# Two-block network: RWKV, attention, gMLP and convolution, then modulated multi-branch layers

A Trainium2 kernel in Tile, and a series of changes to it. Each change is traced through the code, then its result is given.

Most weights arrive through `wload`: a sync-queue DMA fills a `wraw` tile, and `split` makes a high part `whi` and a residual `wlo`, so that each of their products is three matmuls accumulated in PSUM. `first_block` runs `mix0`, the projections, two `conv_ffn` calls and `gmlp`, and ends with a final `layer_norm` and `norm_half`; `second_block` then runs `layer` twice and `store`. Two `modulation` generators compute `modT[0]` and `modT[1]` piece by piece, and each `fill(n)` resumes them for `n` steps between other work (`fill(-1)` runs them to their end). PSUM banks come from four pools through `pmm`, `pss`, `pst` and `psf`. Tile orders every access by the tiles it touches and hands a slot on only when the earlier tile's last access is done.

## The inputs

The reference program's inputs, by name, type and shape:

~~~text
x: float32 [1, 256, 1024]
ab_w_in: float32 [1, 1024, 3328]
ab_shift_mu: float32 [1, 1792]
ab_w0: float32 [1, 512]
ab_w2: float32 [1, 64, 512]
ab_a0: float32 [1, 512]
ab_a2: float32 [1, 64, 512]
ab_g2: float32 [1, 128, 512]
ab_k_k: float32 [1, 512]
ab_k_a: float32 [1, 512]
ab_r_k: float32 [1, 8, 64]
ab_lnx_g: float32 [1, 512]
ab_lnx_b: float32 [1, 512]
ab_lam_q1: float32 [1, 64]
ab_lam_k1: float32 [1, 64]
ab_lam_q2: float32 [1, 64]
ab_lam_k2: float32 [1, 64]
ab_subln_g: float32 [1, 128]
ab_w_out: float32 [1, 1024, 1024]
c_w_in: float32 [1, 1024, 2048]
c_b_in: float32 [1, 2048]
c_ln_g: float32 [1, 1024]
c_ln_b: float32 [1, 1024]
c_w_s: float32 [1, 8, 128, 128]
c_b_s: float32 [1, 8, 128]
c_w_out: float32 [1, 1024, 1024]
ln1_g: float32 [2, 1024]
ln1_b: float32 [2, 1024]
ffn_w_up: float32 [2, 1024, 5632]
ffn_conv_w: float32 [2, 3, 2816]
ffn_conv_b: float32 [2, 2816]
ffn_w_down: float32 [2, 2816, 1024]
ln2_g: float32 [2, 1024]
ln2_b: float32 [2, 1024]
c_2: float32 [1, 1024]
ctx_2: float32 [1, 256, 1024]
c_ctx_2: float32 [1024]
w_mod_2: float32 [2, 1024, 6144]
b_mod_2: float32 [2, 6144]
norm1_g_2: float32 [2, 1024]
norm2_g_2: float32 [2, 1024]
w_in_2: float32 [2, 1024, 6912]
q_norm_g_2: float32 [2, 64]
k_norm_g_2: float32 [2, 64]
attn_sink_2: float32 [2, 8]
hgrn_lb_logits_2: float32 [2, 2, 512]
hgrn_norm_g_2: float32 [2, 128]
w_branch_2: float32 [2, 3, 512, 1024]
w_out_2: float32 [2, 1024, 1024]
w_ff1_2: float32 [2, 1024, 4096]
w_ff2_2: float32 [2, 4096, 1024]
~~~

## The kernel

This version passes the check below. Parts that the changes do not touch are left out, as marked.

~~~python
import math
from contextlib import ExitStack
import numpy as np
import concourse.bass as bass
import concourse.tile as tile
from concourse import mybir
F32 = mybir.dt.float32
F32R = mybir.dt.float32r
U8 = mybir.dt.uint8
AF = mybir.ActivationFunctionType
ALU = mybir.AluOpType
AX = mybir.AxisListType
PSUM = bass.MemoryType.PSUM
D = 1024
S = 256
KC = D // 128
D_FF = 2816
FC = D_FF // 128
FF_GROUPS = ((0, 8), (8, 8), (16, 6))
ALPHA = math.sqrt(2.0)
NEG = -1e30
QPERM = (0, 4, 1, 5, 2, 6, 3, 7)
DECAY_C = -0.5 * math.exp(-0.5)
COLS = (
# ... lines 25 to 34 left out
COL_AT = {}
# ... lines 36 to 39 left out
NCOLS = _o
ROWS = [("lnx_g", 512), ("lnx_b", 512), ("subln", 128), ("lam", 256)]
ROWS2 = [("qn0", 64), ("qn1", 64), ("kn0", 64), ("kn1", 64), ("sink0", 8), ("sink1", 8)]
ROWS3 = [("c_b_v", 1024), ("c_ln_g", 1024), ("c_ln_b", 1024)]
def _offs(rows):
    at, o = {}, 0
    for n, c in rows:
        at[n] = (o, c)
        o += c
    return at, o
ROW_AT, NROWS = _offs(ROWS)
ROW2_AT, NROWS2 = _offs(ROWS2)
ROW3_AT, NROWS3 = _offs(ROWS3)
def _pack_b(w):
    k, n = w.shape
    return np.ascontiguousarray(
        w.reshape(k // 128, 128, n // 128, 128).transpose(2, 1, 0, 3)
    ).reshape(n // 128, 128, k)
def _pack_a(w):
    k, n = w.shape
    return np.ascontiguousarray(
        w.reshape(k // 512, 4, 128, n // 256, 256).transpose(3, 0, 2, 1, 4)
    ).reshape(n // 256 * (k // 512), 128, 1024)
def _col(v):
    return np.asarray(v).reshape(-1, 128).T
# ... lines 65 to 190 left out
class Kern:
    def __init__(self, tc, A, out, es, upto=None, dbg=None):
# ... lines 193 to 196 left out
        mk = lambda n, b, **k: es.enter_context(tc.tile_pool(name=n, bufs=b, **k))
# ... lines 198 to 205 left out
        self.consts()
    def tt(self, out, a, b, op, eng=None):
        (eng or self.dve).tensor_tensor(out, a, b, op)
    def mul(self, out, a, b, eng=None):
        (eng or self.dve).tensor_tensor(out, a, b, ALU.mult)
    def add(self, out, a, b, eng=None):
        (eng or self.dve).tensor_tensor(out, a, b, ALU.add)
    def sub(self, out, a, b, eng=None):
        (eng or self.dve).tensor_tensor(out, a, b, ALU.subtract)
    def ts(self, out, a, s1, s2=None, op0=ALU.mult, op1=ALU.add, eng=None):
        if s2 is None:
            (eng or self.dve).tensor_scalar(out, a, s1, None, op0)
        else:
            (eng or self.dve).tensor_scalar(out, a, s1, s2, op0, op1)
    def stt(self, out, a, s, b, op0, op1):
        self.dve.scalar_tensor_tensor(out, a, s, b, op0, op1)
    def fn(self, out, a, f, bias=0.0, scale=1.0, **k):
        self.act.activation(out, a, f, bias=bias, scale=scale, **k)
    def psum(self, pool, name):
        return pool.tile([128, 512], F32, name=name, tag=pool.name if hasattr(pool, "name") else name)
    def pmm(self):
        return self.pm.tile([128, 512], F32, name="mm")
    def pss(self):
        return self.pS.tile([128, 512], F32, name="ss")
    def pst(self):
        return self.pT.tile([128, 512], F32, name="st")
    def psf(self):
        return self.pF.tile([128, 512], F32, name="sf")
    def col(self, name, i=0, n=1):
        o, c = COL_AT[name]
        return self.cols[:, o + i:o + i + n]
    def mm(self, out, lhsT, rhs, start=True, stop=True, **k):
        self.pe.matmul(out, lhsT, rhs, start=start, stop=stop, **k)
    def tr(self, out, in_):
        p = in_.shape[0]
        self.pe.transpose(out, in_, self.ident[:p, :p])
    def rsqrt(self, out, v, eps):
        if eps:
            self.pool.tensor_scalar(out, v, eps, None, ALU.add)
        self.pool.tensor_tensor(out, out, self.mhalf.to_broadcast(list(out.shape)), ALU.pow)
    def dump(self, name, ap):
        if name in self.dbg:
            self.nc.sync.dma_start(self.dbg[name], ap)
    def consts(self):
        nc, A, cp = self.nc, self.A, self.cp
        dq = nc.gpsimd
        def ld(name, src, shape, dt=F32, q=None):
            t = cp.tile(shape, dt, name=name)
            (q or dq).dma_start(t, src)
            return t
# ... lines 256 to 260 left out
        self.mhalf = cp.tile([128, 1], F32, name="mhalf")
        self.pool.memset(self.mhalf, -0.5)
        self.ones = cp.tile([128, 128], F32, name="ones")
        self.pool.memset(self.ones, 1.0)
        self.q4 = ld("q4", A["k_q4"], [128, 1])
    def wload(self, ap, n=1024):
        raw = self.wr.tile([128, 1024], F32, name="wraw")
        self.nc.sync.dma_start(raw[:, :n], ap)
        hi = self.wh.tile([128, 1024], F32R, name="whi")
        lo = self.wl.tile([128, 1024], F32R, name="wlo")
        self.split(hi[:, :n], lo[:, :n], raw[:, :n])
        return hi, lo
    def split(self, hi, lo, src):
        self.act.copy(hi, src)
        self.sub(lo, src, hi.bitcast(F32))
    def w_stat(self, out, hi, lo, xh, xl, nk, start=True, stop=True, k0=0):
        for k in range(nk):
            wh, wl = hi[:, k * 128:(k + 1) * 128], lo[:, k * 128:(k + 1) * 128]
            a, b = xh[:, k0 + k], xl[:, k0 + k]
            self.mm(out, wh, a, start=start and k == 0, stop=False)
            self.mm(out, wh, b, start=False, stop=False)
            self.mm(out, wl, a, start=False, stop=stop and k == nk - 1)
    def w_stat_steps(self, out, hi, lo, xh, xl, nk):
        for k in range(0, nk, 2):
            self.w_stat(out, hi[:, k * 128:], lo[:, k * 128:], xh, xl, 2, k == 0, k == nk - 2, k)
            yield
    def w_stat_k(self, items, xh, xl, nk=KC):
        for k in range(nk):
            for out, hi, lo, first in items:
                wh, wl = hi[:, k * 128:(k + 1) * 128], lo[:, k * 128:(k + 1) * 128]
                a, b = xh[:, k], xl[:, k]
                self.mm(out, wh, a, start=first and k == 0, stop=False, skip_group_check=True)
                self.mm(out, wh, b, start=False, stop=False, skip_group_check=True)
                self.mm(out, wl, a, start=False, stop=k == nk - 1, skip_group_check=True)
# ... lines 295 to 302 left out
    def nat_gemm(self, w, cb, xh, xl, toks, nh=2):
        banks = [self.pmm() for _ in range(len(toks) // 2)]
        outs = [banks[i // 2][:, (i % 2) * 256:(i % 2) * 256 + 256] for i in range(len(toks))]
        for h in range(nh):
            hi, lo = self.wload(w[cb * nh + h])
            self.w_mov(outs, hi, lo, xh, xl, 4, 256, toks, h == 0, h == nh - 1, k0=4 * h)
        return [b.rearrange("p (t c) -> p t c", t=2) for b in banks]
    def first_block(self):
        tc, nc, A = self.tc, self.nc, self.A
        with ExitStack() as es:
            mk = lambda n, b: es.enter_context(tc.tile_pool(name=n, bufs=b))
            self.fx = mk("fx", 1)
            fz = mk("fz", 1)
            self.lp = fz
            z = fz.tile([128, 2 * D], F32, name="z")
            xh = self.fx.tile([128, KC, S], F32R, name="xh")
            xl = self.fx.tile([128, KC, S], F32R, name="xl")
            with tc.tile_pool(name="xt", bufs=1) as xp:
                xraw = xp.tile([128, KC * S], F32, name="xraw")
                for i in range(4):
                    c = slice(i * 512, i * 512 + 512)
                    nc.sync.dma_start(xraw[:, c], A["xT"][:, c])
                    self.split(xh.rearrange("p k t -> p (k t)")[:, c],
                               xl.rearrange("p k t -> p (k t)")[:, c], xraw[:, c])
            yh, yl = self.mix0(xh, xl)
            nc.gpsimd.dma_start(z, A["x"])
            self.lr = mk("lnr", 1)
            rows = self.norm_rows(0)
            self.nat_out(A["w_ab_out"], yh, yl, z)
            xh, xl = self.layer_norm(z, "ln1", 0, rows)
            rows = self.conv_ffn(0, xh, xl, z, lambda: self.norm_rows(1))
            xh, xl = self.layer_norm(z, "ln2", 0, rows)
            yh, yl = self.gmlp(xh, xl)
            rows = self.norm_rows(2)
            self.nat_out(A["w_c_out"], yh, yl, z, 0)
            xh, xl = self.layer_norm(z, "ln1", 1, rows)
            self.conv_ffn(1, xh, xl, z, self.second_setup)
            with self.norm_pool() as ap:
                self.layer_norm(z, "ln2", 1, None, ap)
                self.norm_half(ap, 0, 1, 0)
    def norm_rows(self, i):
        rows = self.lr.tile([128, 2, D], F32, name="lrow")
        self.nc.sync.dma_start(rows.rearrange("p a c -> p (a c)"),
                                 self.A["lnrows"][i:i + 1].partition_broadcast(128))
        return rows
    def nat_out(self, w, yh, yl, z, early=1):
        load = lambda cb, h: self.wload(w[cb * 2 + h])
        banks = [self.pmm() for _ in range(3)]
        outs = lambda b: [b[:, 0:256], b[:, 256:512]]
        for first, h in ((True, early), (False, 1 - early)):
            for cb in range(3):
                self.w_mov(outs(banks[cb]), *load(cb, h), yh, yl, 4, 256, (0, 1), first, not first, k0=4 * h)
                if not first:
                    self.z_add(z, cb, banks[cb], ALPHA)
        self.last_block(z, yh, yl, [(*load(3, h), 4, 4 * h) for h in range(2)], ALPHA)
    def z_add(self, z, cb, ps, scale):
        zs = z.rearrange("p (t c) -> p t c", t=2)[:, :, cb * 256:(cb + 1) * 256]
        self.stt(zs, zs, scale, ps.rearrange("p (t c) -> p t c", t=2), ALU.mult, ALU.add)
    def last_block(self, z, yh, yl, tiles, scale=1.0):
        banks = [self.pmm(), self.pmm()]
        for i, (hi, lo, nk, k0) in enumerate(tiles):
            for t in range(2):
                self.w_mov([banks[t][:, 0:256]], hi, lo, yh, yl, nk, 256, (t,), i == 0, i == len(tiles) - 1, k0=k0)
        for t in range(2):
            zs = z[:, t * D + 768:t * D + 1024]
            self.stt(zs, zs, scale, banks[t][:, 0:256], ALU.mult, ALU.add)
    def layer_norm(self, z, nm, l, rows, final=None):
        lp = self.lp
        zv = z.rearrange("p (t g c) -> p t g c", t=2, g=4)
        if final:
            self.ss_new()
            banks = [self.pmm() for _ in range(3)] + [self.pss()]
        else:
            banks = [self.pst(), self.pst(), self.pss(), self.pss()]
        for t in range(2):
            st = lp.tile([128, 4, 6], F32, name=f"st{t}")
            mv = lp.tile([128, 2], F32, name=f"mv{t}")
            rs = lp.tile([128, 1], F32, name=f"rs{t}")
            for g in range(4):
                self.dve.bn_stats(st[:, g], zv[:, t, g])
            self.dve.bn_aggr(mv, st)
            self.rsqrt(rs, mv[:, 1:2], 1e-5)
            for h in range(2):
# ... lines 386 to 390 left out
        if not final:
            xh = self.fx.tile([128, KC, S], F32R, name="xh")
            xl = self.fx.tile([128, KC, S], F32R, name="xl")
        for k in range(KC):
# ... lines 395 to 400 left out
            xf = lp.tile([128, S], F32, name="xf", bufs=3)
# ... lines 402 to 416 left out
    def conv_ffn(self, l, xh, xl, z, hook):
        A = self.A
        with ExitStack() as es:
            mk = lambda n, b: es.enter_context(self.tc.tile_pool(name=n, bufs=b))
            hp, gp = mk("ffh", 2), mk("ffg", 2)
            for c0, n in FF_GROUPS:
                hh = hp.tile([128, 8, S], F32R, name="hh")
                hl = hp.tile([128, 8, S], F32R, name="hl")
                for cp in range(n // 2):
                    banks = [self.pmm(), self.pmm()]
                    todo = [(v, j) for v in range(2) for j in range(2)]
                    load = lambda v, j: self.wload(A[f"w_up{l}"][2 * (c0 + 2 * cp + j) + v])
                    out = lambda v, j: banks[v][:, j * 256:(j + 1) * 256]
                    if c0 == 0 and cp == 0:
                        head, todo = todo[:3], todo[3:]
                        self.w_stat_k([(out(v, j), *load(v, j), j == 0) for v, j in head], xh, xl)
                    for v, j in todo:
                        self.w_stat(out(v, j), *load(v, j), xh, xl, KC)
                    gt = gp.tile([128, 2, S + 2], F32, name="gt")
                    self.pool.memset(gt[:, :, 0:2], 0.0)
                    self.act.copy(gt[:, :, 2:], banks[0].rearrange("p (j t) -> p j t", j=2))
                    cv = gp.tile([128, 2, S], F32, name="cv")
                    for j in range(2):
# ... lines 440 to 444 left out
                    th = gp.tile([128, 2, S], F32, name="th")
# ... lines 446 to 453 left out
                def down(cb, k0, nk):
                    if c0 < 16:
                        src = A[f"w_dn{l}"][(c0 // 8) * 8 + cb * 2 + k0 // 4]
                    else:
                        src = A[f"w_dt{l}"][cb][:, k0 * 256:(k0 + nk) * 256]
                    return (*self.wload(src, nk * 256), nk, k0)
# ... lines 460 to 469 left out
    def gmlp(self, xh, xl):
        A, nc = self.A, self.nc
        with ExitStack() as es:
            mk = lambda n, b: es.enter_context(self.tc.tile_pool(name=n, bufs=b))
            gp, rp = mk("gm", 1), mk("gr", 1)
            wst = gp.tile([128, 8, 128], F32, name="wst")
            nc.sync.dma_start(wst, A["w_s"].rearrange("p (g t) -> p g t", g=8))
            triu = gp.tile([128, 128], F32, name="triu")
            nc.sync.dma_start(triu, A["k_triu"])
            self.mul(wst, wst, triu.unsqueeze(1).to_broadcast([128, 8, 128]), self.pool)
            bs = gp.tile([1, 8, 128], F32, name="bs")
            nc.sync.dma_start(bs, A["b_s"].rearrange("p (g t) -> p g t", g=8))
            rows = gp.tile([128, NROWS3], F32, name="rows3")
            nc.sync.dma_start(rows, A["rows3"].partition_broadcast(128))
            bv, lg, lb = rows[:, :1024], rows[:, 1024:2048], rows[:, 2048:]
            v = gp.tile([128, 2, D], F32, name="v")
            uT = gp.tile([128, KC, S], F32, name="uT")
            half = lambda b, k: b[:, k % 2 * 256:k % 2 * 256 + 256]
            gelu_u = lambda b, k: self.fn(uT[:, k], half(b, k), AF.Gelu, bias=self.col("c_b_u", k))
            banks = [self.pmm(), self.pmm()]
            self.w_stat_k([(half(banks[k // 2], k), *self.wload(A["w_c_u"][k]), k % 2 == 0) for k in range(3)], xh, xl)
            for k in range(3):
                gelu_u(banks[k // 2], k)
            for cb in range(4):
                (ps,) = self.nat_gemm(A["w_c_v"], cb, xh, xl, (0, 1))
                sl = slice(cb * 256, cb * 256 + 256)
                self.add(v[:, :, sl], ps, bv[:, sl].unsqueeze(1).to_broadcast([128, 2, 256]))
                self.fn(v[:, :, sl], v[:, :, sl], AF.Gelu)
            st = rp.tile([128, 2, 2, 6], F32, name="st")
            mv = rp.tile([128, 2, 2], F32, name="mv")
            rs = rp.tile([128, 2], F32, name="rs")
# ... lines 501 to 518 left out
            yh = self.fx.tile([128, KC, S], F32R, name="xh")
            yl = self.fx.tile([128, KC, S], F32R, name="xl")
            for kp in range(4):
# ... lines 522 to 530 left out
                self.split(yh[:, sl], yl[:, sl], uT[:, sl])
        return yh, yl
    def shift_mix(self, pool, bank, chunks, tag):
        n = len(chunks)
        pr = pool.tile([128, 2, S + 1], F32, name="pr")
        self.pool.memset(pr[:, :, 0:1], 0.0)
        self.act.copy(pr[:, :n, 1:], bank.rearrange("p (j t) -> p j t", j=2)[:, :n])
        d = pool.tile([128, 2, S], F32, name="d")
        self.sub(d[:, :n], pr[:, :n, 0:S], pr[:, :n, 1:])
        xs = pool.tile([128, 2, S], F32, name=tag)
        for j, c in enumerate(chunks):
            self.stt(xs[:, j], d[:, j], self.col("mu", c), pr[:, j, 1:], ALU.mult, ALU.add)
        return xs
    def mix0(self, xh, xl):
        A, nc, tc = self.A, self.nc, self.tc
        with ExitStack() as es:
            mk = lambda n, b, e=es: e.enter_context(tc.tile_pool(name=n, bufs=b))
            wk = mk("wk", 1)
            rows = wk.tile([128, NROWS], F32, name="rows")
            nc.gpsimd.dma_start(rows, A["rows"].partition_broadcast(128))
            row = lambda n: rows[:, ROW_AT[n][0]:ROW_AT[n][0] + ROW_AT[n][1]]
            wmask = wk.tile([128, 512], F32, name="wmask")
            nc.gpsimd.dma_start(wmask, A["k_wmask"])
            wlev = wk.tile([128, 6, 128], F32, name="wlev")
            nc.gpsimd.dma_start(wlev, A["k_wlev"].rearrange("p (l t) -> p l t", l=6))
            rope = wk.tile([128, 2, 2, 8], F32, name="rope")
            nc.gpsimd.dma_start(rope, A["k_rope1"].rearrange("p (s t d) -> p s t d", s=2, t=2))
            self.ts(row("lnx_g"), row("lnx_g"), 8.0)
            reset = wk.tile([128, S], F32, name="reset")
            self.pool.memset(reset, 1.0)
            self.pool.memset(reset.rearrange("p (c t) -> p c t", t=64)[:, :, 0:1], 0.0)
            hc = wk.tile([128, 4, 4], F32, name="hc")
# ... lines 563 to 566 left out
            ar = wk.tile([128, 4, 2, 256], F32, name="ar")
            bt = wk.tile([128, 4, S], F32, name="bt")
            kt = wk.tile([128, 4, S], F32, name="kt")
            vn = wk.tile([128, 2, 512], F32, name="vn")
            bn = wk.tile([128, 2, 512], F32, name="bn")
            kn = wk.tile([128, 2, 512], F32, name="kn")
            gn = wk.tile([128, 2, 512], F32, name="gn")
            pend = wk.tile([128, 4, 4], F32, name="pend")
            bon = wk.tile([128, 2, 8], F32, name="bon")
            wr = A["w_rwkv"]
            def proj(chunks):
                ps = self.pmm()
                for j, c in enumerate(chunks):
                    hi, lo = self.wload(wr[c])
                    self.w_stat(ps[:, j * 256:(j + 1) * 256], hi, lo, xh, xl, KC)
                return ps
            df = mk("df", 1)
            qT = df.tile([128, 4, S], F32, name="qT")
            kT = df.tile([128, 4, S], F32, name="kT")
            vd = df.tile([128, 2, 512], F32, name="vd")
            with ExitStack() as es2:
                pp = mk("wp", 2, es2)
                p1 = mk("wp1", 1, es2)
                dp = self.diff_proj(df, mk("dq", 1, es2), xh, xl, rope, qT, kT, vd)
                wlora = p1.tile([128, 512], F32, name="wlora")
                nc.gpsimd.dma_start(wlora, A["w_lora"])
                wg2 = p1.tile([128, 512], F32, name="wg2")
                nc.gpsimd.dma_start(wg2, A["w_g2"])
                xsl = self.shift_mix(p1, proj((12, 13)), (12, 13), "xsl")
                lt = p1.tile([128, 2, S], F32, name="lt")
                self.fn(lt[0:64, 0], xsl[0:64, 0], AF.Tanh)
                self.fn(lt[:, 1], xsl[:, 1], AF.Tanh, scale=0.5)
                self.ts(lt[:, 1], lt[:, 1], 0.5, 0.5)
                for t in range(2):
                    ps = self.pst()
                    self.mm(ps, lt[:, 1, t * 128:(t + 1) * 128], wg2)
                    self.act.copy(gn[:, t], ps)
                for j in range(4):
                    kr = self.shift_mix(pp, proj((4 + j, j)), (4 + j, j), "kr")
                    k, r = kr[:, 0], kr[:, 1]
                    ps, pa = self.pss(), self.pss()
                    js = slice(j * 128, j * 128 + 128)
                    self.mm(ps[:, 0:256], wlora[0:64, js], lt[0:64, 0])
                    self.mm(pa[:, 0:256], wlora[64:128, js], xsl[64:128, 0])
                    thw = pp.tile([128, S], F32, name="thw")
                    tha = pp.tile([128, S], F32, name="tha")
# ... lines 613 to 615 left out
                    G = pp.tile([128, S], F32, name="G")
                    self.dve.tensor_tensor_scan(G, reset, thw, 0.0, ALU.mult, ALU.add)
                    P = pp.tile([128, 4, 65], F32, name="P")
                    self.pool.memset(P[:, :, 0:1], 1.0)
                    self.fn(P[:, :, 1:65], G.rearrange("p (c t) -> p c t", t=64), AF.Exp)
                    Pi = pp.tile([128, S], F32, name="Pi")
                    self.fn(Pi, G, AF.Exp, scale=-1.0)
                    self.pool.tensor_copy(pend[:, j], P[:, :, 64])
                    kk = pp.tile([128, S], F32, name="kk")
                    self.ts(kk, k, self.col("k_k", j))
                    sq = pp.tile([128, S], F32, name="sq")
                    self.fn(sq, kk, AF.Square)
                    ps = self.pss()
                    for t in range(2):
                        self.mm(ps[:, 2 * t:2 * t + 2], sq[:, t * 128:(t + 1) * 128], self.b2)
                    rk = pp.tile([128, 4], F32, name="rk")
                    self.ts(rk, ps[:, 0:4], 1e-24, op0=ALU.max)
                    self.rsqrt(rk, rk, 0.0)
                    rb = pp.tile([128, 4, 64], F32, name="rb")
                    self.pool.tensor_copy(rb, rk.unsqueeze(2).to_broadcast([128, 4, 64]))
                    ps = self.pss()
                    for t in range(2):
                        self.tr(ps[:, t * 128:(t + 1) * 128],
                                rb[:, 2 * t:2 * t + 2].rearrange("p e d -> p (e d)"))
                    self.stt(kk, kk, -1.0, ps[:, 0:256], ALU.mult, ALU.mult)
                    c4 = lambda ap: ap.rearrange("p (t c i) -> p t c i", t=2, c=2)
# ... lines 642 to 656 left out
                    for t in range(2):
                        self.mm(ps[:, 2 * t:2 * t + 2], pb[:, t * 128:(t + 1) * 128], self.b2)
                    self.dve.tensor_copy(bon[:, :, 2 * j:2 * j + 2],
                                         ps[:, 0:4].rearrange("p (t e) -> p t e", t=2))
                    ps = self.pss()
                    for i, src in enumerate((bt, kt)):
                        for t in range(2):
# ... lines 664 to 668 left out
                    next(dp, None)
                for j in range(0, 4, 2):
                    vs = self.shift_mix(pp, proj((8 + j, 9 + j)), (8 + j, 9 + j), "kr")
                    ps = self.pss()
                    for i in range(2):
                        for t in range(2):
# ... lines 675 to 683 left out
            self.yh = self.fx.tile([128, KC, S], F32R, name="xh")
            self.yl = self.fx.tile([128, KC, S], F32R, name="xl")
# ... lines 686 to 690 left out
    def wkv(self, es, side, ar, bt, kt, vn, bn, kn, gn, pend, bon, wmask, wlev, row):
        mk = lambda n, b: es.enter_context(self.tc.tile_pool(name=n, bufs=b))
        mp, qp = mk("wm", 16), mk("wq", 1)
        inv = ExitStack()
        tp = inv.enter_context(self.tc.tile_pool(name="wt", bufs=2))
        Ms = [[], []]
        Q = [[None, None], [None, None]]
        groups = [(t, g) for t in range(2) for g in range(2)]
        for t, g in groups:
            for h in range(4 * g, 4 * g + 4):
# ... lines 701 to 705 left out
                m = mp.tile([128, 4, 128], F32, name="M")
                self.mul(m.rearrange("p a b -> p (a b)"), ps, wmask)
                Ms[t].append(m)
            q = qp.tile([128, 4, 128], F32, name=f"Q{t}{g}")
# ... lines 710 to 713 left out
        for lev in range(1, 6):
            for t, g in groups:
                q = Q[t][g]
                N = tp.tile([128, 4, 128], F32, name="N", bufs=2)
# ... lines 718 to 722 left out
                T = tp.tile([128, 4, 128], F32, name="T", bufs=3)
# ... lines 724 to 727 left out
                Z = tp.tile([128, 4, 128], F32, name="Z", bufs=2)
# ... lines 729 to 739 left out
        for t in range(2):
# ... lines 741 to 743 left out
            X0 = cp.tile([128, 512], F32, name="X0")
            self.act.copy(X0, ps)
            X0s.append(X0)
            Us.append(cp.tile([128, 512], F32, name="U"))
        states = []
        def step(t, c):
# ... lines 750 to 772 left out
            sn = cp.tile([128, 4, 64], F32, name="S", bufs=4)
# ... lines 774 to 779 left out
        def y_mm(t):
            M, U = Ms[t], Us[t]
# ... lines 782 to 792 left out
        def y_norm(t, py):
            y = cp.tile([128, 512], F32, name="y")
            yv = y.rearrange("p (h v) -> p h v", h=8)
            b8 = lambda ap: ap.unsqueeze(2).to_broadcast([128, 8, 64])
            s8 = cp.tile([128, 8], F32, name="s8")
# ... lines 798 to 802 left out
            sq = cp.tile([128, 512], F32, name="sq")
# ... lines 804 to 809 left out
            bv = cp.tile([128, 512], F32, name="sq")
# ... lines 811 to 844 left out
    def diff_proj(self, df, dq, xh, xl, rope, qT, kT, vd):
        A = self.A
        for i, dst in ((0, qT), (1, kT)):
            n = dq.tile([128, 2, 512], F32, name="qn")
            for cb in range(2):
                (ps,) = self.nat_gemm(A["w_diff"], 2 * i + cb, xh, xl, (0, 1))
                self.act.mul(n[:, :, cb * 256:(cb + 1) * 256], ps, 0.125 if i == 0 else 1.0)
                if cb == 0:
                    yield
            nv = n.rearrange("p t (g d) -> p t g d", d=64)
            u1, u2 = nv[:, :, :, 0:8], nv[:, :, :, 8:16]
            cs = rope[:, 0].unsqueeze(2).to_broadcast([128, 2, 8, 8])
            sn = rope[:, 1].unsqueeze(2).to_broadcast([128, 2, 8, 8])
            tmp = dq.tile([128, 4, 2, 8, 8], F32, name="tmp")
            self.mul(tmp[:, 0], u1, cs)
            self.mul(tmp[:, 1], u2, sn)
            self.mul(tmp[:, 2], u1, sn)
            self.mul(tmp[:, 3], u2, cs)
            self.sub(u1, tmp[:, 0], tmp[:, 1])
            self.add(u2, tmp[:, 2], tmp[:, 3])
            for t in range(2):
                ps = self.pst()
                for h in range(4):
                    self.tr(ps[:, h * 128:(h + 1) * 128], n[:, t, h * 128:(h + 1) * 128])
                self.act.copy(dst[:, :, t * 128:(t + 1) * 128], ps.rearrange("p (h t) -> p h t", h=4))
            yield
        for cb in range(2):
            (ps,) = self.nat_gemm(A["w_diff"], 4 + cb, xh, xl, (0, 1))
            self.act.copy(vd[:, :, cb * 256:(cb + 1) * 256], ps)
            yield
    def diff_attn(self, es, qT, kT, vd, row):
        mk = lambda n, b: es.enter_context(self.tc.tile_pool(name=n, bufs=b))
        da, d1 = mk("da", 2), mk("d1", 1)
        lr = row("lam").rearrange("p (i d) -> p i d", d=64)
        lam = d1.tile([128, 2], F32, name="lam")
        lt = d1.tile([128, 2, 64], F32, name="ltmp")
# ... lines 881 to 883 left out
        nlam = d1.tile([128, 1], F32, name="nlam")
# ... lines 885 to 887 left out
        sg = d1.tile([128, 128], F32, name="sg")
        self.ts(sg, row("subln"), (1.0 - lam_init) * math.sqrt(128.0))
        def scores(t, h):
            nk = 128 * (t + 1)
            pv = [self.pss(), self.pss()]
            mx = da.tile([128, 2], F32, name="mx")
# ... lines 894 to 898 left out
            sm = da.tile([128, 2], F32, name="sm")
            E = da.tile([128, 2, S], F32, name="E")
# ... lines 901 to 904 left out
            at = da.tile([128, S], F32, name="at")
# ... lines 906 to 908 left out
        def values(t, h, at, po):
# ... lines 910 to 913 left out
            aT = da.tile([128, S], F32, name="aT")
# ... lines 915 to 918 left out
        def finish(t, po):
            o = da.tile([128, 4, 128], F32, name="o", bufs=1)
            ss = da.tile([128, 4], F32, name="ssq")
# ... lines 922 to 942 left out
    def modulation_setup(self):
        cp = self.cp
        c2 = cp.tile([128, KC, 2], F32, name="c2")
        t2 = cp.tile([128, KC, 2], F32, name="t2")
        self.pool.tensor_copy(c2[:, :, 0], self.col("c", 0, 8))
        self.pool.tensor_copy(c2[:, :, 1], self.col("c_ctx", 0, 8))
        self.fn(t2, c2, AF.Tanh, scale=0.5)
        self.ts(t2, t2, 0.5, 0.5)
        self.cs = cp.tile([128, KC, 32], F32, name="cs")
        self.pool.memset(self.cs, 0.0)
        self.mul(self.cs[:, :, 0:2], c2, t2)
        self.modT = [cp.tile([128, 48, 2], F32, name=f"mod{l}") for l in (0, 1)]
    def fill(self, n):
        while n and self.fillers:
            try:
                next(self.fillers[0])
                n -= 1
            except StopIteration:
                self.fillers.pop(0)
    def modulation(self, l, quads):
        for qd in quads:
            ps = self.psf()
            for k in range(KC):
                raws = []
                for i in range(2):
                    raw = self.wr.tile([128, 1024], F32, name="wraw")
                    self.nc.sync.dma_start(raw, self.A[f"w_mod{l}"][(qd * KC + k) * 2 + i])
                    raws.append(raw)
                for j in (2, 3, 0, 1):
                    self.mm(ps[32 * j:32 * j + 32], self.cs[:, k],
                            raws[j // 2][:, (j % 2) * 512:(j % 2) * 512 + 512],
                            start=k == 0, stop=k == KC - 1, skip_group_check=True)
                if k < KC - 1:
                    yield
            m4 = self.wr.tile([128, 1024], F32, name="wraw")[:, :512]
            self.act.copy(m4, ps)
            ps = self.psf()
            for i in range(4):
                self.mm(ps[:, 8 * i:8 * i + 8], m4[:, i * 128:(i + 1) * 128], self.sel)
            o = self.modT[l][:, qd * 16:qd * 16 + 16]
            self.add(o.rearrange("p (j i) s -> p j i s", j=4),
                     ps[:, 0:32].rearrange("p (i j s) -> p j i s", i=4, j=4),
                     self.col(f"b_mod{l}", qd * 16, 16).rearrange("p (j i) -> p j i", j=4).unsqueeze(3)
                     .to_broadcast([128, 4, 4, 2]))
            yield
    def second_setup(self):
        A, nc = self.A, self.nc
        mk = lambda n, b: self.es.enter_context(self.tc.tile_pool(name=n, bufs=b, side="right"))
        cp = mk("c2", 1)
        self.X = cp.tile([128, KC, 2 * S], F32, name="X")
        self.hh = cp.tile([128, KC, 2 * S], F32R, name="hh2")
        self.hl = cp.tile([128, KC, 2 * S], F32R, name="hl2")
        def ld(name, src, shape, dt=F32):
            t = cp.tile(shape, dt, name=name)
            nc.sync.dma_start(t, src)
            return t
# ... lines 999 to 1004 left out
        self.hmask = cp.tile([128, 7, 128], U8, name="hmask")
        with self.tc.tile_pool(name="hm", bufs=1, side="right") as hp:
            hm = hp.tile([128, 7, 128], F32, name="hm")
# ... lines 1008 to 1010 left out
        self.g1 = cp.tile([128, 2, KC, 2], F32, name="g1")
# ... lines 1012 to 1017 left out
    def lower_bounds(self, cp):
        l0, l1 = self.col("lb0", 0, 8), self.col("lb1", 0, 8)
        e = cp.tile([128, 2, 8], F32, name="lbe")
        m = cp.tile([128, 8], F32, name="lbm")
# ... lines 1022 to 1027 left out
        p = cp.tile([128, 2, 8], F32, name="lbp")
        self.mul(p, e, m.unsqueeze(1).to_broadcast([128, 2, 8]))
        lb = cp.tile([128, 2, 8], F32, name="lb")
# ... lines 1031 to 1033 left out
        co = cp.tile([128, 4, 2, 8], F32, name="lbc")
# ... lines 1035 to 1041 left out
    def norm_pool(self):
        return self.tc.tile_pool(name="an", bufs=2, side="right")
    def ss_new(self):
        self.ssb, self.ssq, self.ss_open = self.pst(), [], set()
    def ss_chunk(self, ap, k, s):
        sl = slice(s * S, s * S + S)
        sq = ap.tile([128, S], F32, name=f"sq{s}", bufs=4)
# ... lines 1049 to 1057 left out
    def norm_half(self, ap, l, n, s):
        mod, o, sl = self.modT[l], 24 * (n - 1), slice(s * S, s * S + S)
        A = ap.tile([128, KC], F32, name="A")
        self.stt(A, mod[:, o + 8:o + 16, s], 1.0, self.col(f"n{n}g{l}", 0, 8), ALU.add, ALU.mult)
        part = ap.tile([128, S], F32, name="part", bufs=1)
        self.act.copy(part, self.ssb[:, sl])
        ps = self.pst()
        for t in range(2):
            self.mm(ps[:, t:t + 1], part[:, t * 128:(t + 1) * 128], self.q4)
        rs = ap.tile([128, 2], F32, name="rs")
        self.ts(rs, ps[:, 0:2], 1.0 / D)
        self.rsqrt(rs, rs, 1e-6)
        bc = self.pst()
        for t in range(2):
            dg = ap.tile([128, 128], F32, name="dg")
            self.ts(dg, self.ident, rs[:, t:t + 1])
            self.mm(bc[:, t * 128:(t + 1) * 128], self.ones, dg)
        for k in range(KC):
            v = ap.tile([128, S], F32, name="v")
            f = ap.tile([128, S], F32, name="f")
            h = self.hh[:, k, sl]
            self.mul(v, self.X[:, k, sl], bc[:, 0:S])
            self.fn(h, v, AF.Identity, bias=mod[:, o + k, s:s + 1], scale=A[:, k:k + 1])
            self.ts(f, v, A[:, k:k + 1], mod[:, o + k, s:s + 1])
            self.sub(self.hl[:, k, sl], f, h.bitcast(F32))
    def head_gemm(self, banks, tiles, T, x_first=True):
        halves = range(T // S) if x_first else reversed(range(T // S))
        for s in halves:
            sl = slice(s * S, s * S + S)
            self.w_stat_k([(b[:, sl], hi, lo, True) for b, (hi, lo) in zip(banks, tiles)],
                          self.hh[:, :, sl], self.hl[:, :, sl])
    def res_chunks(self, l, m, T, w, xh, xl, gate, norm=None):
        halves = [slice(s * S, s * S + S) for s in range(T // S)]
        tail = 3 if norm and T > S else 0
        def res(c, ps, s):
            sl = halves[s]
            self.stt(self.X[:, c, sl], ps[:, sl], gate(c, s), self.X[:, c, sl], ALU.mult, ALU.add)
            if norm:
                self.ss_chunk(ap, c, s)
        with ExitStack() as es:
# ... lines 1098 to 1100 left out
            for c in range(KC - tail):
# ... lines 1102 to 1104 left out
                for s in range(len(halves)):
                    res(c, ps, s)
            todo = [(c, self.wload(w[c]), self.pmm()) for c in range(KC - tail, KC)]
            for s in range(len(halves)):
                sl = halves[s]
# ... lines 1110 to 1113 left out
                if norm:
                    self.norm_half(ap, *norm, s)
                    if not tail or s:
                        self.fill(2)
    def layer(self, l):
        tc, A = self.tc, self.A
        T = 2 * S if l == 0 else S
        ns, nt = T // S, T // 128
        self.ts(self.g1[:, l], self.modT[l][:, 16:24], 0.5)
        mk = lambda e, n, b, **k: e.enter_context(tc.tile_pool(name=n, bufs=b, **k))
        hh, hl = self.hh, self.hl
        with ExitStack() as es:
# ... lines 1126 to 1128 left out
            brA = [bp.tile([128, 4, T], F32R, name=f"brA{p}") for p in "hl"]
            brB = [bp.tile([128, 4, T], F32R, name=f"brB{p}") for p in "hl"]
            vn = mk(es, "vp", 1).tile([128, 4, 512], F32, name="vn")
            self.gates_head(l, T, tgp, l == 1)
            with ExitStack() as es1:
                right = mk(es1, "fo1", 1, side="right"), mk(es1, "fob", 2, side="right")
                with ExitStack() as es2:
# ... lines 1136 to 1142 left out
                    for t in range(4):
                        for _ in range(ns):
                            next(fo)
                        next(at)
                    next(fo, None)
                    es1.close()
                    acc = mk(es3, "acc", 1, side="right").tile([128, KC, T], F32, name="acc")
                    side = self.merge(l, 0, T, brA, acc, tgp)
                    for _ in at:
                        for _ in range(2 // ns):
                            next(side, None)
                    for _ in side:
                        pass
            brA = [bp.tile([128, 4, T], F32R, name=f"brA{p}") for p in "hl"]
# ... lines 1157 to 1159 left out
            mx = [mp.tile([128, KC, T], F32R, name=f"m{p}") for p in "hl"]
# ... lines 1161 to 1164 left out
        with ExitStack() as es:
            up, rp = mk(es, "ff", 2), mk(es, "fr", 2)
            for g in range(4):
                uh = up.tile([128, KC, T], F32R, name="uh")
                ul = up.tile([128, KC, T], F32R, name="ul")
                def act(c, ps):
                    r = rp.tile([128, T], F32, name="r")
                    q = rp.tile([128, T], F32, name="q", bufs=1)
# ... lines 1173 to 1192 left out
    def gates_head(self, l, T, tgp, x_first):
# ... lines 1194 to 1197 left out
        for b in banks:
            tg = tgp.tile([128, T], F32, name="tg")
            self.fn(tg, b[:, :T], AF.Tanh, scale=0.5)
            self.first_gates.append(tg)
    def attention(self, l, T, es, br):
# ... lines 1203 to 1205 left out
        mk = lambda n, b: es.enter_context(tc.tile_pool(name=n, bufs=b))
        a1, ab = mk("at1", 1), mk("atb", 2)
        gq = a1.tile([128, 2, 64], F32, name="gq")
        self.ts(gq[:, 0], row(f"qn{l}"), 0.125 * 8.0)
        self.ts(gq[:, 1], row(f"kn{l}"), 8.0)
        va = a1.tile([128, 4, 128], F32, name="va")
        CS = a1.tile([128, 2, 2, 2, 64], F32, name="CS")
# ... lines 1213 to 1221 left out
        qk = a1.tile([128, 4, 640], F32, name="qk")
# ... lines 1223 to 1230 left out
        qT = a1.tile([128, 4, T], F32, name="qT")
        kT = a1.tile([128, 512], F32, name="kT")
        pk = self.pss()
        for t in range(4):
# ... lines 1235 to 1237 left out
            sq = ab.tile([128, 4 * S], F32, name=f"PT{t % 2}", bufs=1)[:, 0:640].rearrange("p (h d) -> p h d", d=64)
            ss = ab.tile([128, 10], F32, name="ssq")
# ... lines 1240 to 1270 left out
        for s in range(T // S):
# ... lines 1272 to 1274 left out
            for j in range(4):
                PT = [ab.tile([128, 4, S], F32, name=f"PT{e}", bufs=1) for e in range(2)]
                for qt in range(2):
                    for e in range(2):
# ... lines 1279 to 1286 left out
                        m = ab.tile([128, 4], F32, name="m")
# ... lines 1288 to 1290 left out
                        E = ab.tile([128, 512], F32, name="E")
# ... lines 1292 to 1316 left out
    def fourier(self, l, T, f1, fb, br):
        A, nt = self.A, T // 128
        a = f1.tile([128, nt, 512], F32, name="a")
# ... lines 1320 to 1323 left out
        for s in range(T // S):
            for g in range(4):
# ... lines 1326 to 1329 left out
                pc = fb.tile([128, S], F32, name="pc")
# ... lines 1331 to 1334 left out
                w = fb.tile([128, 127], F32, name="w")
                self.act.copy(w, ps[:, 256:383])
                y = fb.tile([128, S], F32, name="y")
# ... lines 1338 to 1343 left out
    def hgrn(self, l, T, es, br, vn, side):
# ... lines 1345 to 1347 left out
        mk = lambda n, b: es.enter_context(self.tc.tile_pool(name=n, bufs=b))
        h1, hb = mk("h1", 1), mk("hb", 1)
        def parity(tl, s, o, n, B):
            return bass.AP(tl.tensor, tl.offset + s * 2 * S + o,
                           [list(tl.ap[0]), [2 * B, n // (2 * B)], [S + B, 2], [1, B]])
        hg = h1.tile([128, 1], F32, name="hg")
        self.ts(hg, self.col(f"hg{l}"), 0.5 * math.sqrt(128.0))
        for h in range(4):
            F = hb.tile([128, 2, 512], F32, name="F")
            KT = hb.tile([128, 2, 2, S], F32, name="KT")
            QT = hb.tile([128, 2, 2, S], F32, name="QT")
            q2 = hb.tile([128, 512], F32, name="q2")
            ks = hb.tile([128, 512], F32, name="ks")
            sv = lambda ap: ap.rearrange("p (s t) -> p s t", t=S)
            for d in range(2):
# ... lines 1363 to 1365 left out
                th = hb.tile([128, 512], F32, name="th", bufs=2)
# ... lines 1367 to 1373 left out
            th = hb.tile([128, 512], F32, name="th", bufs=2)
# ... lines 1375 to 1382 left out
            sg = hb.tile([128, T], F32, name="sg", bufs=2)
            self.fn(sg, ps[:, :T], AF.Tanh, scale=0.5)
            self.stt(sg, sg, 1.0, ps[:, :T], ALU.add, ALU.mult)
            At = hb.tile([128, nt, 128], F32, name="At")
            Ax = hb.tile([128, ns, 2, 128], F32, name="Ax")
# ... lines 1388 to 1394 left out
            for lev in range(8):
                B = 1 << lev
# ... lines 1397 to 1399 left out
                if lev < 7:
                    Fn = hb.tile([128, 2, 2 * n], F32, name=f"F{n}")
                    self.mul(Fn.rearrange("p d (s n) -> p d s n", s=2), fv[:, :, :, :, 0], fv[:, :, :, :, 1], self.pool)
                    Ft = Fn
                for s in range(2):
                    if s < ns:
                        ps = self.pss()
                        pv = ps[:, 0:S].rearrange("p (t c) -> p t c", c=128)
                        if lev < 7:
                            kc = hb.tile([128, S], F32, name="kc", bufs=2)
# ... lines 1410 to 1434 left out
            kn = hb.tile([128, 4, 128], F32, name="kn")
# ... lines 1436 to 1442 left out
            st = hb.tile([128, 2, 128], F32, name="st")
# ... lines 1444 to 1453 left out
            on = hb.tile([128, 512], F32, name="ks")[:, :T].rearrange("p (t v) -> p t v", t=nt)
            ss = hb.tile([128, 4], F32, name="ss4")
# ... lines 1456 to 1467 left out
    def merge(self, l, n, T, br, acc, tgp, mx=None):
        A = self.A
        for c in range(KC):
            if n == 0 and c < len(self.first_gates):
                tg = self.first_gates[c]
            else:
                hi, lo = self.wload(A[f"w_gate{l}"][n * 8 + c])
                ps = self.pmm()
                yield from self.w_stat_steps(ps[:, :T], hi, lo, self.hh[:, :, :T], self.hl[:, :, :T], KC)
                tg = tgp.tile([128, T], F32, name="tg")
                self.fn(tg, ps[:, :T], AF.Tanh, scale=0.5)
            hi, lo = self.wload(A[f"w_br{l}"][n * 8 + c], 512)
            ps = self.pmm()
            yield from self.w_stat_steps(ps[:, :T], hi, lo, *br, 4)
            if n == 0:
                self.stt(acc[:, c], tg, 1.0, ps[:, :T], ALU.add, ALU.mult)
            else:
                self.stt(tg, tg, 1.0, ps[:, :T], ALU.add, ALU.mult)
                if n == 1:
                    self.add(acc[:, c], acc[:, c], tg, self.pool)
                else:
                    self.add(tg, acc[:, c], tg)
                    self.split(mx[0][:, c], mx[1][:, c], tg)
    def store(self):
        with self.tc.tile_pool(name="ot", bufs=2) as op:
            for t in range(2):
                for h in range(2):
                    ps = self.pst()
                    for k in range(4):
                        self.tr(ps[:, k * 128:(k + 1) * 128], self.X[:, 4 * h + k, t * 128:(t + 1) * 128])
                    o = op.tile([128, 512], F32, name="o")
                    self.act.copy(o, ps)
                    self.nc.sync.dma_start(self.out[0, t * 128:(t + 1) * 128, h * 512:(h + 1) * 512], o)
    def second_block(self):
        for l in range(2):
            if l:
                self.fill(-1)
            self.layer(l)
            self.dump(f"xl{l}", self.X[:, :, 0:S])
            if self.upto == f"layer{l}":
                return
        self.store()
    def run(self):
        self.modulation_setup()
        self.fillers = [self.modulation(0, range(3)), self.modulation(1, range(3))]
        if self.upto != "second":
            self.first_block()
        self.dump("X", self.X[:, :, 0:S])
        self.second_block()
def build(tc, A, out, upto=None, dbg=None):
    with ExitStack() as es:
        k = Kern(tc, A, out, es, upto, dbg)
        k.run()
def kernel(**inputs):
# ... lines 1522 to 1525 left out
    A = {n: nc.dram_tensor("in_" + n, a.shape, mybir.dt.from_np(a.dtype), kind="ExternalInput").ap()
         for n, a in arrays.items()}
    out = nc.dram_tensor("out_0", (1, S, D), F32, kind="ExternalOutput").ap()
# ... lines 1529 to 1533 left out
~~~

## The check

Each version is built for the chip and then run in the instruction-level simulator with its race detector on. The run must end, and the outputs must be finite and agree with the reference within bounds. A version can fail by a data race (a PSUM bank conflict among them), a semaphore race, a deadlock, NaN or inf, wrong values, a read of memory that it has not written, or a refusal by the build. The simulator fills memory that was never written with NaN and refuses most reads of bytes that still belong to an earlier tile. Tile gives a tile its slot at its first write; tiles of one tag take their slots in the order in which the code first writes them, while other ready work may be reordered; a deadlock over slots is found when the kernel is built.

## Change 1, to the kernel above

This one passes the check and is taken as given; a later change starts from it.

~~~diff
--- before.py
+++ after.py
@@ -1113,8 +1113,6 @@
                     res(c, ps, s)
                 if norm:
                     self.norm_half(ap, *norm, s)
-                    if not tail or s:
-                        self.fill(2)
     def layer(self, l):
         tc, A = self.tc, self.A
         T = 2 * S if l == 0 else S
~~~

## Change 2, on top of change 1

This one passes the check and is taken as given; some later changes start from it.

~~~diff
--- before.py
+++ after.py
@@ -371,7 +371,7 @@
         zv = z.rearrange("p (t g c) -> p t g c", t=2, g=4)
         if final:
             self.ss_new()
-            banks = [self.pmm() for _ in range(3)] + [self.pss()]
+            banks = [self.pss(), self.pss(), self.psf(), self.pst()]
         else:
             banks = [self.pst(), self.pst(), self.pss(), self.pss()]
         for t in range(2):
@@ -429,7 +429,9 @@
                     out = lambda v, j: banks[v][:, j * 256:(j + 1) * 256]
                     if c0 == 0 and cp == 0:
                         head, todo = todo[:3], todo[3:]
-                        self.w_stat_k([(out(v, j), *load(v, j), j == 0) for v, j in head], xh, xl)
+                        head = [(out(v, j), *load(v, j), j == 0) for v, j in head]
+                        self.fill(3)
+                        self.w_stat_k(head, xh, xl)
                     for v, j in todo:
                         self.w_stat(out(v, j), *load(v, j), xh, xl, KC)
                     gt = gp.tile([128, 2, S + 2], F32, name="gt")
@@ -487,7 +489,9 @@
             half = lambda b, k: b[:, k % 2 * 256:k % 2 * 256 + 256]
             gelu_u = lambda b, k: self.fn(uT[:, k], half(b, k), AF.Gelu, bias=self.col("c_b_u", k))
             banks = [self.pmm(), self.pmm()]
-            self.w_stat_k([(half(banks[k // 2], k), *self.wload(A["w_c_u"][k]), k % 2 == 0) for k in range(3)], xh, xl)
+            head = [(half(banks[k // 2], k), *self.wload(A["w_c_u"][k]), k % 2 == 0) for k in range(3)]
+            self.fill(2)
+            self.w_stat_k(head, xh, xl)
             for k in range(3):
                 gelu_u(banks[k // 2], k)
             for cb in range(4):
@@ -1077,8 +1081,13 @@
             f = ap.tile([128, S], F32, name="f")
             h = self.hh[:, k, sl]
             self.mul(v, self.X[:, k, sl], bc[:, 0:S])
-            self.fn(h, v, AF.Identity, bias=mod[:, o + k, s:s + 1], scale=A[:, k:k + 1])
-            self.ts(f, v, A[:, k:k + 1], mod[:, o + k, s:s + 1])
+            a, b = A[:, k:k + 1], mod[:, o + k, s:s + 1]
+            if k % 2:
+                self.fn(h, v, AF.Identity, bias=b, scale=a)
+                self.ts(f, v, a, b)
+            else:
+                self.fn(f, v, AF.Identity, bias=b, scale=a)
+                self.act.copy(h, f)
             self.sub(self.hl[:, k, sl], f, h.bitcast(F32))
     def head_gemm(self, banks, tiles, T, x_first=True):
         halves = range(T // S) if x_first else reversed(range(T // S))
@@ -1146,9 +1155,13 @@
                     es1.close()
                     acc = mk(es3, "acc", 1, side="right").tile([128, KC, T], F32, name="acc")
                     side = self.merge(l, 0, T, brA, acc, tgp)
+                    steps = 0
                     for _ in at:
                         for _ in range(2 // ns):
                             next(side, None)
+                        steps += 1
+                        if steps % 8 == 0:
+                            self.fill(1)
                     for _ in side:
                         pass
             brA = [bp.tile([128, 4, T], F32R, name=f"brA{p}") for p in "hl"]
~~~

## Change 3, on top of change 2

~~~diff
--- before.py
+++ after.py
@@ -319,13 +319,18 @@
             xl = self.fx.tile([128, KC, S], F32R, name="xl")
             with tc.tile_pool(name="xt", bufs=1) as xp:
                 xraw = xp.tile([128, KC * S], F32, name="xraw")
+                head = []
                 for i in range(4):
+                    if i % 2 == 0:
+                        head.append(self.wload(A["w_rwkv"][12 + i // 2]))
                     c = slice(i * 512, i * 512 + 512)
                     nc.sync.dma_start(xraw[:, c], A["xT"][:, c])
                     self.split(xh.rearrange("p k t -> p (k t)")[:, c],
                                xl.rearrange("p k t -> p (k t)")[:, c], xraw[:, c])
-            yh, yl = self.mix0(xh, xl)
-            nc.gpsimd.dma_start(z, A["x"])
+            self.modulation_setup()
+            self.fillers = [self.modulation(0, range(3)), self.modulation(1, range(3))]
+            yh, yl = self.mix0(xh, xl, head)
+            nc.sync.dma_start(z, A["x"])
             self.lr = mk("lnr", 1)
             rows = self.norm_rows(0)
             self.nat_out(A["w_ab_out"], yh, yl, z)
@@ -545,21 +550,16 @@
         for j, c in enumerate(chunks):
             self.stt(xs[:, j], d[:, j], self.col("mu", c), pr[:, j, 1:], ALU.mult, ALU.add)
         return xs
-    def mix0(self, xh, xl):
+    def mix0(self, xh, xl, head):
         A, nc, tc = self.A, self.nc, self.tc
         with ExitStack() as es:
             mk = lambda n, b, e=es: e.enter_context(tc.tile_pool(name=n, bufs=b))
             wk = mk("wk", 1)
             rows = wk.tile([128, NROWS], F32, name="rows")
-            nc.gpsimd.dma_start(rows, A["rows"].partition_broadcast(128))
             row = lambda n: rows[:, ROW_AT[n][0]:ROW_AT[n][0] + ROW_AT[n][1]]
             wmask = wk.tile([128, 512], F32, name="wmask")
-            nc.gpsimd.dma_start(wmask, A["k_wmask"])
             wlev = wk.tile([128, 6, 128], F32, name="wlev")
-            nc.gpsimd.dma_start(wlev, A["k_wlev"].rearrange("p (l t) -> p l t", l=6))
             rope = wk.tile([128, 2, 2, 8], F32, name="rope")
-            nc.gpsimd.dma_start(rope, A["k_rope1"].rearrange("p (s t d) -> p s t d", s=2, t=2))
-            self.ts(row("lnx_g"), row("lnx_g"), 8.0)
             reset = wk.tile([128, S], F32, name="reset")
             self.pool.memset(reset, 1.0)
             self.pool.memset(reset.rearrange("p (c t) -> p c t", t=64)[:, :, 0:1], 0.0)
@@ -578,10 +578,10 @@
             pend = wk.tile([128, 4, 4], F32, name="pend")
             bon = wk.tile([128, 2, 8], F32, name="bon")
             wr = A["w_rwkv"]
-            def proj(chunks):
+            def proj(chunks, tiles=(None, None)):
                 ps = self.pmm()
                 for j, c in enumerate(chunks):
-                    hi, lo = self.wload(wr[c])
+                    hi, lo = tiles[j] or self.wload(wr[c])
                     self.w_stat(ps[:, j * 256:(j + 1) * 256], hi, lo, xh, xl, KC)
                 return ps
             df = mk("df", 1)
@@ -593,10 +593,10 @@
                 p1 = mk("wp1", 1, es2)
                 dp = self.diff_proj(df, mk("dq", 1, es2), xh, xl, rope, qT, kT, vd)
                 wlora = p1.tile([128, 512], F32, name="wlora")
-                nc.gpsimd.dma_start(wlora, A["w_lora"])
+                nc.sync.dma_start(wlora, A["w_lora"])
                 wg2 = p1.tile([128, 512], F32, name="wg2")
-                nc.gpsimd.dma_start(wg2, A["w_g2"])
-                xsl = self.shift_mix(p1, proj((12, 13)), (12, 13), "xsl")
+                nc.sync.dma_start(wg2, A["w_g2"])
+                xsl = self.shift_mix(p1, proj((12, 13), head), (12, 13), "xsl")
                 lt = p1.tile([128, 2, S], F32, name="lt")
                 self.fn(lt[0:64, 0], xsl[0:64, 0], AF.Tanh)
                 self.fn(lt[:, 1], xsl[:, 1], AF.Tanh, scale=0.5)
@@ -636,7 +636,7 @@
                     self.ts(rk, ps[:, 0:4], 1e-24, op0=ALU.max)
                     self.rsqrt(rk, rk, 0.0)
                     rb = pp.tile([128, 4, 64], F32, name="rb")
-                    self.pool.tensor_copy(rb, rk.unsqueeze(2).to_broadcast([128, 4, 64]))
+                    self.dve.tensor_copy(rb, rk.unsqueeze(2).to_broadcast([128, 4, 64]))
                     ps = self.pss()
                     for t in range(2):
                         self.tr(ps[:, t * 128:(t + 1) * 128],
@@ -670,7 +670,13 @@
                     pv = ps.rearrange("p (i t d) -> p i t d", i=2, t=2)
                     self.act.copy(bn[:, :, js], pv[:, 0])
                     self.act.copy(kn[:, :, js], pv[:, 1])
+                    if j == 0:
+                        nc.sync.dma_start(rope, A["k_rope1"].rearrange("p (s t d) -> p s t d", s=2, t=2))
                     next(dp, None)
+                nc.sync.dma_start(wmask, A["k_wmask"])
+                nc.sync.dma_start(wlev, A["k_wlev"].rearrange("p (l t) -> p l t", l=6))
+                nc.sync.dma_start(rows, A["rows"].partition_broadcast(128))
+                self.ts(row("lnx_g"), row("lnx_g"), 8.0)
                 for j in range(0, 4, 2):
                     vs = self.shift_mix(pp, proj((8 + j, 9 + j)), (8 + j, 9 + j), "kr")
                     ps = self.pss()
@@ -1519,10 +1525,7 @@
                 return
         self.store()
     def run(self):
-        self.modulation_setup()
-        self.fillers = [self.modulation(0, range(3)), self.modulation(1, range(3))]
-        if self.upto != "second":
-            self.first_block()
+        self.first_block()
         self.dump("X", self.X[:, :, 0:S])
         self.second_block()
 def build(tc, A, out, upto=None, dbg=None):
~~~

The change preloads two `w_rwkv` tiles as `head` for `proj`, moves modulation setup into `first_block`, defers the constant loads in `mix0` to the sync queue, and moves the `rb` copy to `dve`. Two things are to be checked: whether `rope`, `wmask`, `wlev` and `rows` are written before their first reads, and whether the `whi` and `wlo` slots held by `head` are released before later `wload` calls need them.

`diff_proj` is a generator, so `dp = self.diff_proj(...)` runs none of its body. The `rope` DMA stands one line before the first `next(dp, None)`, and `cs = rope[:, 0]` comes on the second resume. The DMAs of `wmask`, `wlev` and `rows` follow four resumes. `diff_attn`, which reads `row("lam")` and `row("subln")`, takes `vd`, which `dp` writes on resumes five and six. `wkv`, which reads `wmask` and is handed `wlev`, takes `pend` for all four `j`, and the new DMAs directly follow the loop that writes it. `lnx_g` is loaded once and scaled once. Tile orders each read behind its DMA, so every first read finds data.

`head` holds two `whi` and two `wlo` tiles. `conv_ffn` keeps three such pairs live for `w_stat_k`, so at least three slots exist. In `proj((12, 13), head)`, `tiles[j] or self.wload(wr[c])` takes both tuples and loads nothing; 2 × 24 matmuls are their last readers and need only `xh`, `xl` and one `pmm()` bank. `self.modulation_setup()` and the creation of the generators issue no `wload`. The slots come free for the next `proj`.

Verdict: it passes the check.

Result: the version passed the check.

## Change 4, to the kernel above

~~~diff
--- before.py
+++ after.py
@@ -666,7 +666,13 @@
                     pv = ps.rearrange("p (i t d) -> p i t d", i=2, t=2)
                     self.act.copy(bn[:, :, js], pv[:, 0])
                     self.act.copy(kn[:, :, js], pv[:, 1])
+                    if j == 0:
+                        nc.sync.dma_start(rope, A["k_rope1"].rearrange("p (s t d) -> p s t d", s=2, t=2))
                     next(dp, None)
+                nc.sync.dma_start(wmask, A["k_wmask"])
+                nc.sync.dma_start(wlev, A["k_wlev"].rearrange("p (l t) -> p l t", l=6))
+                nc.sync.dma_start(rows, A["rows"].partition_broadcast(128))
+                self.ts(row("lnx_g"), row("lnx_g"), 8.0)
                 for j in range(0, 4, 2):
                     vs = self.shift_mix(pp, proj((8 + j, 9 + j)), (8 + j, 9 + j), "kr")
                     ps = self.pss()
@@ -1077,8 +1083,13 @@
             f = ap.tile([128, S], F32, name="f")
             h = self.hh[:, k, sl]
             self.mul(v, self.X[:, k, sl], bc[:, 0:S])
-            self.fn(h, v, AF.Identity, bias=mod[:, o + k, s:s + 1], scale=A[:, k:k + 1])
-            self.ts(f, v, A[:, k:k + 1], mod[:, o + k, s:s + 1])
+            a, b = A[:, k:k + 1], mod[:, o + k, s:s + 1]
+            if k % 2:
+                self.fn(h, v, AF.Identity, bias=b, scale=a)
+                self.ts(f, v, a, b)
+            else:
+                self.fn(f, v, AF.Identity, bias=b, scale=a)
+                self.act.copy(h, f)
             self.sub(self.hl[:, k, sl], f, h.bitcast(F32))
     def head_gemm(self, banks, tiles, T, x_first=True):
         halves = range(T // S) if x_first else reversed(range(T // S))
~~~

The change adds later sync-queue loads of `rope`, `wmask`, `wlev` and `rows` and another `lnx_g` scaling while keeping the earlier ones, and for even `k` in `norm_half` derives `h` from `f`. Two things are to be checked: whether `lnx_g` holds exactly 8.0 times its loaded value when read, and whether `h` plus `hl` still reproduces `f` for every `k`.

`rows` is first loaded on the gpsimd queue, and `self.ts(row("lnx_g"), row("lnx_g"), 8.0)` scales it. The new sync DMA overwrites the whole tile, 512 + 512 + 128 + 256 = 1408 columns, from the same `A["rows"]`, and the second `self.ts` scales that fresh copy. Tile tracks the overwrite and the read after it, so the order is scale, reload, scale. `lnx_g` ends at 8.0 times the loaded value, not 64. `rope`, `wmask` and `wlev` receive the bytes they already held, so a reader on either side of a reload sees the same values.

For odd `k`, `self.fn` writes `h` and `self.ts` writes `f`, as before. For even `k`, `self.fn` writes `f` in fp32 and `self.act.copy(h, f)` rounds it. The Trainium skill ("ScalarE: Activation LUTs") states that the engine computes `func(scale * in + bias)` in fp32, so `f` is the same affine value up to rounding. In both branches the last line is `self.sub(self.hl[:, k, sl], f, h.bitcast(F32))`, ordered after both writers. `hl` is the residual of that very `h`, and the pair reproduces `f`.

Verdict: it passes the check.

Result: the version passed the check.

## Change 5, on top of change 2

~~~diff
--- before.py
+++ after.py
@@ -319,7 +319,10 @@
             xl = self.fx.tile([128, KC, S], F32R, name="xl")
             with tc.tile_pool(name="xt", bufs=1) as xp:
                 xraw = xp.tile([128, KC * S], F32, name="xraw")
+                head = []
                 for i in range(4):
+                    if i % 2 == 0:
+                        head.append(self.wload(A["w_rwkv"][12 + i // 2]))
                     c = slice(i * 512, i * 512 + 512)
                     nc.sync.dma_start(xraw[:, c], A["xT"][:, c])
                     self.split(xh.rearrange("p k t -> p (k t)")[:, c],
@@ -430,7 +433,7 @@
                     if c0 == 0 and cp == 0:
                         head, todo = todo[:3], todo[3:]
                         head = [(out(v, j), *load(v, j), j == 0) for v, j in head]
-                        self.fill(3)
+                        self.fill(2)
                         self.w_stat_k(head, xh, xl)
                     for v, j in todo:
                         self.w_stat(out(v, j), *load(v, j), xh, xl, KC)
~~~

The change issues two `wload` calls for `w_rwkv` tiles into a list `head` in `first_block`, which `mix0` does not receive, and lowers the `conv_ffn` `fill` from three steps to two. Two things are to be checked: whether the `whi` and `wlo` slots of the unread `head` tiles are released for later loads, and whether no `modulation` quad still holds `psf()` when the final `layer_norm` writes its bank.

`head.append(self.wload(A["w_rwkv"][12 + i // 2]))` runs for `i` = 0 and 2. Each call writes one `wraw`, one `whi` and one `wlo` tile, and the last access to all three is inside `split`. Tile releases a tile after its recorded accesses, and a reference in a Python list is not one. These slots return, and `conv_ffn` binds a `head` of its own.

A `modulation` quad takes eight steps: seven yields in its `k` loop and one after `self.add`. The printed calls before the final `layer_norm` gave 3 + 2 + 3 = 8 in the version it starts from, which passes with a `psf()` bank there and so ended on a whole quad; they now give 2 + 2 + 2 = 6, so `k` = 6 and 7 remain and the quad keeps its `psf()` tile. Of eight PSUM banks (the Trainium skill, "PSUM — Partial Sum Buffer"), three `pmm()`, two `pst()` and two `pss()` leave `psf()` one.

`layer_norm` waits for that bank. `norm_half` waits for its `self.ssb`, `head_gemm` for `self.hh`, and `layer(0)`'s weights hold `whi` and `wlo`, so unsplit raws fill `wraw` ahead of the quad's last loads. Nothing in this circle can advance.

Verdict: it deadlocks.

Result: the version deadlocked.

~~~text
DeadlockException: Deadlock detected!
Tile whi_9091 (needed by I-9093, InstTensorCopy from kernel.py::274) is waiting for a slot of tag 'whi' (without tag= or offset=, a tile's tag is its name) of pool 'whi' (bufs=4); all of that tag's slots are held by whi_8857, whi_8863, whi_8869, whi_9037.
Tile sf_8696 (needed by I-8714, InstMatmult from kernel.py::241) is waiting for a slot of tag 'sf' (without tag= or offset=, a tile's tag is its name) of pool 'psf' (bufs=1); all of that tag's slots are held by sf_3052.
Tile wraw_9335 (needed by I-9336, InstDMACopy from kernel.py::268) is waiting for a slot of tag 'wraw' (without tag= or offset=, a tile's tag is its name) of pool 'wraw' (bufs=4); all of that tag's slots are held by wraw_9089, wraw_9147, wraw_9201, wraw_9281.
[cut]
~~~
